# A change to a kernel

A Trainium2 kernel in Tile for eight cores. Each change is traced through the code before it is run; then its result is given, and at the end why.

## The inputs

From the reference program:

~~~python
D_MODEL = 1024
BATCH = 1
SEQ = 1024
DEPTH = 2
N_MIXERS = 2
N_POOL_LAYERS = (DEPTH + 1) // 2
N_MLSTM_LAYERS = DEPTH // 2
POOL_WINDOWS = (2, 4, 8, 16)
N_POOL_GROUPS = len(POOL_WINDOWS)
POOL_GROUP_DIM = D_MODEL // N_POOL_GROUPS
N_HEADS = 4
DV = D_MODEL // N_HEADS
DQK = DV // 2
CHUNK = 64
QK_W = N_HEADS * DQK
V_W = N_HEADS * DV
MLSTM_IN_W = 2 * QK_W + 2 * V_W + 2 * N_HEADS
D_FF = int(math.ceil(8 * D_MODEL / 3 / 256) * 256)
EPS = 1e-6
kernel_name = "hybrid_pool_mlstm_swiglu_trunk"
_drawn_inputs = setup_float32
def setup_float32(seed: int = 0) -> dict:
    key = jax.random.key(0)
    ks = jax.random.split(key, 16)
    f32 = jnp.float32
    nrm = lambda k, shape, s: jax.random.normal(k, shape, f32) * s
    fgate_bias = jnp.linspace(3.0, 6.0, N_HEADS, dtype=f32)
    gate_bias = jnp.concatenate([
        nrm(ks[6], (N_MLSTM_LAYERS, N_HEADS), 0.1),
        fgate_bias[None, :] + nrm(ks[7], (N_MLSTM_LAYERS, N_HEADS), 0.1)], axis=-1)
    return {
        "x": nrm(ks[0], (BATCH, SEQ, D_MODEL), 1.0),
        "pool_norm": 1.0 + nrm(ks[1], (N_POOL_LAYERS, D_MODEL), 0.02),
        "pool_w": nrm(ks[2], (N_POOL_LAYERS, N_POOL_GROUPS, POOL_GROUP_DIM, POOL_GROUP_DIM), POOL_GROUP_DIM ** -0.5),
        "pool_scale": 0.5 + nrm(ks[3], (N_POOL_LAYERS, D_MODEL), 0.05),
        "mlstm_norm": 1.0 + nrm(ks[4], (N_MLSTM_LAYERS, D_MODEL), 0.02),
        "mlstm_w_in": nrm(ks[5], (N_MLSTM_LAYERS, D_MODEL, MLSTM_IN_W), D_MODEL ** -0.5),
        "mlstm_gate_bias": gate_bias,
        "mlstm_head_norm": 1.0 + nrm(ks[8], (N_MLSTM_LAYERS, V_W), 0.02),
        "mlstm_w_out": nrm(ks[9], (N_MLSTM_LAYERS, V_W, D_MODEL), V_W ** -0.5),
        "ffn_norm": 1.0 + nrm(ks[10], (DEPTH, D_MODEL), 0.02),
        "ffn_w_in": nrm(ks[11], (DEPTH, D_MODEL, 2 * D_FF), D_MODEL ** -0.5),
        "ffn_w_out": nrm(ks[12], (DEPTH, D_FF, D_MODEL), D_FF ** -0.5),
        "final_norm": 1.0 + nrm(ks[13], (D_MODEL,), 0.02),
    }
def setup_float32(seed=0):
    import zlib
    import numpy as np
    out = dict(_drawn_inputs(seed))
    spreads = {}
    factors = {'pool_norm': 4.416, 'mlstm_norm': 3.206, 'mlstm_head_norm': 6.903, 'final_norm': 2.741}
    for name, (base, spread) in spreads.items():
        noise = np.random.default_rng([zlib.crc32(name.encode()), seed]).standard_normal(out[name].shape)
        drawn = base * np.exp(spread * noise) if base else spread * noise
        out[name] = __import__('jax').numpy.asarray(drawn.astype(out[name].dtype))
    for name, factor in factors.items():
        out[name] = (out[name] * factor).astype(out[name].dtype)
    return out
def setup_inputs():
    return {k: jnp.asarray(v).astype(jnp.bfloat16) for k, v in setup_float32(0).items()}
~~~

## The kernel

This version passes the check below. Parts that the changes do not touch are left out, as marked.

~~~python
import numpy as np
import ml_dtypes
import concourse.bass as bass
from concourse import mybir
from concourse.libnrt import (
    PhysicalAddress,
    get_dma_mask_from_physical,
    logical_to_physical_core_id,
)
F32 = mybir.dt.float32
BF16 = mybir.dt.bfloat16
ACTF = mybir.ActivationFunctionType
ALU = mybir.AluOpType
AX = mybir.AxisListType
POOL = mybir.EngineType.Pool
D = 1024
KB = 8
T = 256
DFF = 2816
FH = DFF // 2
NF = FH // 128
WINS = (2, 4, 8, 16)
EPS = 1e-6
BIG = 1e30
LNEXP = "natural_log_exp_and_others"
CHUNKS = ((0, 2), (2, 3), (5, 3), (8, 3))
GROUPS = [list(range(8))]
def input_shard_spec():
    return {
        "mlstm_w_out": (None, "hbm", None),
        "mlstm_head_norm": (None, "hbm"),
    }
# ... lines 33 to 51 left out
def _coef_tables():
    tab = np.zeros((4, 16), np.float32)
    for p in range(4):
        for k in range(3):
            j = p ^ (k + 1)
            for k2 in range(3):
                l = p ^ (k2 + 1)
                tab[p, k * 3 + k2] = 1.0 if (j < p and j <= l < p) else 0.0
            tab[p, 9 + k] = 1.0 if j < p else 0.0
            tab[p, 12 + k] = 0.0 if j < p else -BIG
    return tab
def _bounce(phys, dst):
    pa = PhysicalAddress.from_phys(dst)
    return pa, get_dma_mask_from_physical(phys, dst)
def kernel(tc, ins, outs):
# ... lines 67 to 85 left out
    with ExitStack() as es:
        es.enter_context(tc.manual_schedule(engines={mybir.EngineType.PE, mybir.EngineType.Activation, mybir.EngineType.DVE}))
        const = es.enter_context(tc.tile_pool(name="const", bufs=1))
        wpool = es.enter_context(tc.tile_pool(name="wts", bufs=1))
        act_p = es.enter_context(tc.tile_pool(name="acts", bufs=1))
        work = es.enter_context(tc.tile_pool(name="work", bufs=3))
        ps = es.enter_context(tc.tile_pool(name="psum", bufs=1, space=bass.MemoryType.PSUM))
        def bank(dt=F32):
            return ps.tile([128, 512 if dt == F32 else 1024], dt, name="bank", tag="bank", bufs=8)
        SYNC = mybir.DependencyInfo(mybir.DependencyClass.Sync, mybir.DependencyReason.DATA)
        x = ins["x"]
        identb = const.tile([128, 128], BF16, name="identb")
        xh = act_p.tile([128, D], BF16, name="xh", tag="vt")
        xb = act_p.tile([128, 2, D], BF16, name="xb", tag="og")
        band = act_p.tile([128, 4, 144], BF16, name="band", tag="gT")
        band1 = act_p.tile([128, 4, 128], BF16, name="band1", tag="kw")
        bandh = const.tile([128, 4, 16], BF16, name="bandh")
        vrow = const.tile([8, 128], BF16, name="vrow")
        vrowf = const.tile([16, 128], BF16, name="vrowf")
        pw = wpool.tile([128, 4, 2, 256], BF16, name="pw", tag="pw")
        vrow2 = const.tile([12, 128], BF16, name="vrow2")
        vsrc = ((vrow, 0, "pool_norm", 8), (vrowf, 0, "ffn_norm", 16), (vrow2, 0, "mlstm_norm", 8), (vrow2, 8, "mlstm_head_norm", 4))
        def vload(eng, i):
            t_, r0, nm, n = vsrc[i]
            eng.dma_start(t_[r0 : r0 + n, :], ins[nm][:, :].rearrange("l (r c) -> (l r) c", c=128))
        pws = ins["pool_w"][0].rearrange("g (cb p) d -> p g cb d", p=128)
        pws_ = act_p.tile([128, 4, 2, 256], BF16, name="pws", tag="fin")
        sbc = act_p.tile([128, D], BF16, name="sbc", tag="fsb")
        srow = const.tile([1, D], BF16, name="srow")
        ones1 = const.tile([128, 128], BF16, name="ones1")
        nc.vector.memset(ones1[:], 1.0)
        wrm = const.tile([128, 512], BF16, name="wrm")
# ... lines 118 to 134 left out
        def wload(dst, src):
            depth = depth_now[0]
            inst = nc.sync.dma_start(dst, src)
            if len(loads) >= depth:
                tc.add_manual_dep(inst.ins, loads[-depth].ins.name, SYNC, reason="few loads in flight")
            loads.append(inst)
# ... lines 141 to 145 left out
        def load_later(n, after):
            for i in range(n):
                wload(*later.pop(0))
                if i == 0:
                    tc.add_manual_dep(loads[-1].ins, after.ins.name, SYNC, reason="exchange first")
        def load_ffn(l, small_loads=None):
            for c, (b0, nb) in enumerate(CHUNKS):
                n = nb * 128
                tg = wpool.tile([128, KB, n], BF16, name=f"wg{l}{c}", tag=f"wg{c}")
                tu = wpool.tile([128, KB, n], BF16, name=f"wu{l}{c}", tag=f"wu{c}")
# ... lines 156 to 166 left out
            for c, (b0, nb) in enumerate(CHUNKS):
                t_ = wo[l][c] = wpool.tile([128, nb, D], BF16, name=f"wo{l}{c}", tag=f"wo{c}")
# ... lines 169 to 173 left out
        def queue_out1():
            for w in range(2):
                off = par * FH if w == 0 else FH - par * FH
                for c, (b0, nb) in enumerate(CHUNKS):
                    src = w_out[1, bass.ds(off + b0 * 128, nb * 128), bass.ds(par * 512, 512)].rearrange("(fb p) d -> p fb d", p=128)
                    later.append((wo[1][c][:, :, w * 512 : (w + 1) * 512], src))
        wm = ins["mlstm_w_in"]
        wgt = wpool.tile([128, KB, 4], BF16, name="wgt")
        tabs = const.tile([128, 3, 128], F32, name="tabs")
        tri, maskbig, identf = tabs[:, 0, :], tabs[:, 1, :], tabs[:, 2, :]
        gb = const.tile([128, 4], BF16, name="gb")
        coef = const.tile([128, 16], F32, name="coef")
        gfin = const.tile([128, 512], BF16, name="gfin")
        def cols(off, n):
            return wm[0, :, bass.ds(off, n)].rearrange("(kb p) n -> p kb n", p=128)
        def small_loads():
            vload(nc.sync, 2)
            vload(nc.sync, 3)
            nc.sync.dma_start(tabs[:], tab_d[:, :].rearrange("p (a t) -> p a t", a=3))
            nc.sync.dma_start(gb[:, 0:2], ins["mlstm_gate_bias"][0, bass.ds(par * 2, 2)].partition_broadcast(128))
            nc.sync.dma_start(gb[:, 2:4], ins["mlstm_gate_bias"][0, bass.ds(par * 2 + 4, 2)].partition_broadcast(128))
            nc.sync.dma_start(coef[:], coef_d[bass.ds(pr, 1), :].flatten().partition_broadcast(128))
        load_ffn(0, small_loads)
        depth_now[0] = 3
        wkq = wpool.tile([128, KB, 512], BF16, name="wkq", tag="wkq")
        wk, wq = wkq[:, :, 0:256], wkq[:, :, 256:512]
        wvo = wpool.tile([128, KB, 1024], BF16, name="wvo", tag="wvo")
        wv, wog = wvo[:, :, 0:512], wvo[:, :, 512:1024]
        wmo = wpool.tile([128, 4, D], BF16, name="wmo")
# ... lines 203 to 218 left out
        ssq = const.tile([128, 4], F32, name="ssq")
        nc.vector.memset(ssq[:], 1.0)
        epsb = const.tile([128, 1], F32, name="epsb")
        nc.vector.memset(epsb[:], EPS)
        lneps = const.tile([128, 1], F32, name="lneps")
        nc.vector.memset(lneps[:], float(np.log(EPS)))
        ones_d = const.tile([128, 128], BF16, name="ones_d")
        nc.vector.memset(ones_d[:], 1.0 / D)
        ones_h = const.tile([128, 128], BF16, name="ones_h")
        nc.vector.memset(ones_h[:], 1.0 / 256)
        onesf = const.tile([128, 128], F32, name="onesf")
        nc.vector.memset(onesf[:], 1.0)
        zer = const.tile([128, 128], F32, name="zer")
        nc.vector.memset(zer[:], 0.0)
        def keep_warm(n):
            wps = bank()
            for _ in range(n):
                nc.tensor.matmul(wps[:], lhsT=ones1[:], rhs=wrm[:], start=True, stop=True)
        keep_warm(10)
        junk = [act_p.tile([128, 512], BF16, name=f"junk{i}", tag=("yo", "yo1")[i]) for i in range(2)]
        ssv = const.tile([128, 4], F32, name="ssv")
        nc.vector.memset(ssv[:], 1.0)
        rs = const.tile([128, 4], F32, name="rs")
        def ssq_split(src, np_, c):
            nc.scalar.activation(junk[0][0:np_, :], src[:, 0:512], ACTF.Square, accum_out=ssq[0:np_, c : c + 1])
            nc.vector.scalar_tensor_tensor(
                junk[1][0:np_, :], src[:, 512:D], 1.0, src[:, 512:D], op0=ALU.mult, op1=ALU.mult, accum_out=ssv[0:np_, c : c + 1]
            )
        def rstd_small(dst, src):
            nc.scalar.activation(dst, src, ACTF.Ln, scale=1.0 / D, bias=epsb[:])
            nc.scalar.activation(dst, dst, ACTF.Exp, scale=-0.5)
        def transposes(b):
            xp = bank(BF16)
            for j in range(KB):
                nc.tensor.transpose(xp[:, j * 128 : (j + 1) * 128], xb[:, b, j * 128 : (j + 1) * 128], identb[:])
            return xp
# ... lines 255 to 270 left out
        vec = const.tile([128, 24], F32, name="vec")
        vec2 = const.tile([128, 12], F32, name="vec2")
# ... lines 273 to 280 left out
        bs0 = act_p.tile([128, 4, 144], BF16, name="bs0", tag="qI")
        bs1 = const.tile([128, 4, 128], BF16, name="bs1")
        bsh = const.tile([128, 4, 16], BF16, name="bsh")
# ... lines 284 to 287 left out
        g_pool, g_ml, g_f = vec[:, 0:8], vec2[:, 0:8], (vec[:, 8:16], vec[:, 16:24])
        hn = vec2[:, 8:12]
        HS = (slice(0, 128), slice(128, 256))
        ALLT = slice(0, T)
        hT = act_p.tile([128, KB, T], F32, name="hT", tag="hT")
        pooled = act_p.tile([128, KB, T], BF16, name="pooled", tag="sb")
# ... lines 294 to 308 left out
        def square(src, n):
            sq = work.tile([128, 512], BF16, name="sq", tag="sq", bufs=4)
            sq = sq[:, 0 : n * 128].rearrange("p (j t) -> p j t", j=n)
            nc.scalar.activation(sq, src, ACTF.Square)
            return sq
        def norm_mm(sqp, sqs, n0, n1):
            n = n1 - n0
            for jj in range(n):
                nc.tensor.matmul(sqp, lhsT=ones_d[:], rhs=sqs[:, jj, :], start=n0 + jj == 0, stop=n0 + jj == KB - 1)
        def rstd(sqp, n):
            rb = work.tile([128, n], F32, name="rb", tag=f"rb{n}", bufs=2)
            nc.scalar.activation(rb[:], sqp, ACTF.Ln, bias=epsb[:])
            nc.scalar.activation(rb[:], rb[:], ACTF.Exp, scale=-0.5)
            return rb
        def scale_h(xn, gv, rb, hs):
            for j in range(KB):
                nc.vector.scalar_tensor_tensor(
                    xn[:, j, hs], hT[:, j, hs], gv[:, j : j + 1], rb[:], op0=ALU.mult, op1=ALU.mult
                )
        sqs = []
        def pool_mix(g):
# ... lines 330 to 338 left out
            sq = work.tile([128, 512], BF16, name="sq", tag="sq", bufs=4)
# ... lines 340 to 342 left out
            sqs.append(sqv)
        def norm_half(r, hf, xn, gv, between=None):
            sqp = bank()
            for p, (a, b) in enumerate(PCS):
                norm_mm(sqp[:, 0:128], r[p], a, b)
            if between:
                between()
            rb = rstd(sqp[:, 0:128], 128)
            scale_h(xn, gv, rb, HS[hf])
        xn0 = act_p.tile([128, KB, T], BF16, name="xn0", tag="xn")
        a0 = act_p.tile([128, NF, T], BF16, name="a0", tag="ffa")
# ... lines 354 to 369 left out
        def ffn0_act(gu, f):
            sg = work.tile([128, T], F32, name="sg", tag="sg", bufs=2)
            nc.scalar.activation(sg[:], gu[:, 0:T], ACTF.Silu)
            nc.vector.tensor_tensor(a0[:, f, :], gu[:, T : 2 * T], sg[:], op=ALU.mult)
# ... lines 374 to 390 left out
        for hf in range(2):
            scale_h(xn0, g_f[0], rstd(sqp0[hf][:, 0:128], 128), HS[hf])
        gus = {}
        sb = act_p.tile([128, 2, 1024], BF16, name="sb", tag="sb")
        rv0 = act_p.tile([128, 2, 1024], BF16, name="rv0", tag="rv0")
        rv1 = act_p.tile([128, 2, 1024], BF16, name="rv1", tag="rv1")
        rcv = act_p.tile([128, 3, 2, 260], BF16, name="rcv")
        scv = act_p.tile([128, 3, 4], F32, name="scv")
        def pair_send(cc, pieces):
            for arm in tc.SwitchCoreId([POOL], n=128):
                dst = arm.pa.phys ^ 1
                assert dst == logical_to_physical_core_id(arm.logical ^ 1, 0, trn_type="TRN2")
                pa, mask = _bounce(arm.pa.phys, dst)
                inc = bin(mask).count("1")
                for rv_, sd, sem in pieces:
                    sd = sd(arm.logical % 2) if callable(sd) else sd
                    rv_ = rv_(arm.logical % 2) if callable(rv_) else rv_
                    cc.remote_dma(rv_, sd, remote_sem=sem, pid=pa.pnc, routing_id=pa.rid, dma_engine_mask=mask)
            return inc
        def quad_send(cc, pieces):
            for arm in tc.SwitchCoreId([POOL], n=128):
                dsts = [logical_to_physical_core_id(arm.logical ^ (2 * (k + 1)), 0, trn_type="TRN2") for k in range(3)]
                order = sorted(range(3), key=lambda k: bin(get_dma_mask_from_physical(arm.pa.phys, dsts[k])).count("1"))
                masks, taken = {}, 0
                for k in order:
                    m = get_dma_mask_from_physical(arm.pa.phys, dsts[k])
                    free = [e for e in range(16) if (m & ~taken) >> e & 1][:4]
# ... lines 418 to 420 left out
                for src, dst, sem in pieces:
                    transfers = []
                    for k in range(3):
                        pa, _ = _bounce(arm.pa.phys, dsts[k])
                        transfers.append(
                            bass.RemoteDMATransfer(
                                dma_engine_mask=masks[k],
# ... lines 428 to 435 left out
        PCS = ((0, 4), (4, 6), (6, 8))
        def hview(t_, hf, p):
            a, b = PCS[p]
            return t_[:, hf, a * 128 : b * 128]
        gT = act_p.tile([128, 4, T], BF16, name="gT", tag="gT")
        sent = [None]
        def out_half(mm, hf, hooks={}, defer=False):
            hs = HS[hf]
            adds = []
            for a, b in PCS:
                op = bank()
                if mm is None:
                    if a in hooks:
                        hooks[a]()
                    for blk in range(4):
                        for j in range(a, b):
                            nc.tensor.matmul(
                                op[:, (j - a) * 128 : (j - a + 1) * 128],
                                lhsT=wmo[:, blk, j * 128 : (j + 1) * 128],
                                rhs=gT[:, blk, hs],
                                start=blk == 0 and j == a,
                                stop=blk == 3,
                                skip_group_check=True,
                            )
                else:
                    for j in range(a, b):
                        if j in hooks:
                            hooks[j]()
                        mm(j, op[:, (j - a) * 128 : (j - a + 1) * 128], hs)
                n = (b - a) * 128
                if b in hooks and b == KB:
                    hooks[b]()
                sent[0] = nc.scalar.copy(sb[:, hf, a * 128 : b * 128], op[:, 0:n])
                if b == KB and b + 1 in hooks:
                    hooks[b + 1]()
                adds.append((hT[:, a:b, hs], op[:, 0:n].rearrange("p (j t) -> p j t", j=b - a)))
                if a == 0 or b == KB or not defer:
                    for hq, o in adds:
                        nc.vector.tensor_tensor(hq, hq, o, op=ALU.add)
                    adds = []
        def send_half(cc, rv, hf, sems):
            inc = pair_send(cc, [(hview(rv, hf, p), hview(sb, hf, p), sems[hf * 3 + p]) for p in range(3)])
            for p in range(3):
                cc.wait_inc(sems[hf * 3 + p], inc, acquire=[hview(rv, hf, p)])
        r0_add = [None]
        def recv_piece(rv, hf, p, dve=False):
            a, b = PCS[p]
            hq = hT[:, a:b, HS[hf]]
            r0_add[0] = nc.vector.tensor_tensor(hq, hq, hview(rv, hf, p).rearrange("p (j t) -> p j t", j=b - a), op=ALU.add)
            if not dve:
                return square(hq, b - a)
            sq = work.tile([128, 512], BF16, name="sq", tag="sq", bufs=4)
            sq = sq[:, 0 : (b - a) * 128].rearrange("p (j t) -> p j t", j=b - a)
            nc.vector.tensor_tensor(sq, hq, hq, op=ALU.mult)
            return sq
        def recv_half(rv, hf, dve=False):
            return [recv_piece(rv, hf, p, dve and p == 2) for p in range(3)]
        shared = [rv0[:], rv1[:], rcv[:], scv[:]]
        with tc.collective(replica_groups=GROUPS, shared_outs=shared, sems=15, alternate_barrier_sems=True) as cc:
            for f in range(2):
# ... lines 496 to 500 left out
            for f in range(2, NF):
                gus[f] = bank()
                ffn0_mm(gus, (f,), ALLT, False)
                ffn0_act(gus[f], f)
            nc.scalar.preload_act_table_set(LNEXP)
            def mm_ffn0(j, o, hs):
                for c, (b0, nb) in enumerate(CHUNKS):
                    for i in range(nb):
                        f = b0 + i
                        nc.tensor.matmul(
                            o, lhsT=wo[0][c][:, i, j * 128 : (j + 1) * 128], rhs=a0[:, f, hs], start=f == 0, stop=f == NF - 1
                        )
            xm = act_p.tile([128, KB, T], BF16, name="xm", tag="xn")
# ... lines 514 to 527 left out
            gt = work.tile([128, 2, 4], F32, name="gt", bufs=1)
            lf = work.tile([128, 3, 2], F32, name="lf", bufs=1)
            atok = work.tile([128, 2, 2], F32, name="atok", bufs=1)
            Ml = work.tile([128, 2, T], F32, name="Ml", bufs=1)
            kT = act_p.tile([128, 2, T], BF16, name="kT")
            qT = act_p.tile([128, 2, T], BF16, name="qT")
            vt = act_p.tile([128, 2, 512], BF16, name="vt", tag="vt")
            og = act_p.tile([128, 2, 4, 128], F32, name="og", tag="og")
            gps = {}
            def gates_mm(tb, vp=None):
                gp = gps[tb] = bank()
                for k in range(KB):
                    nc.tensor.matmul(gp[:, 0:4], lhsT=xm[:, k, HS[tb]], rhs=wgt[:, k, :], start=k == 0, stop=k == KB - 1)
                    if vp is not None:
                        nc.tensor.matmul(vp[:], lhsT=xm[:, k, HS[tb]], rhs=wv[:, k, :], start=k == 0, stop=k == KB - 1)
            e1 = work.tile([128, 2, 2], F32, name="e1", bufs=1)
            def gates_a(tb):
                nc.vector.tensor_tensor(gt[:, tb, :], gps[tb][:, 0:4], gb[:], op=ALU.add)
                ft = gt[:, tb, 2:4]
                nc.vector.scalar_tensor_tensor(e1[:, tb], ft, -1.0, ft, op0=ALU.mult, op1=ALU.min)
                nc.scalar.activation(e1[:, tb], e1[:, tb], ACTF.Exp)
                nc.scalar.activation(e1[:, tb], e1[:, tb], ACTF.Ln, bias=1.0)
            def gates_b(tb):
                for i in ((2,) if tb else (0, 1)):
                    nc.vector.scalar_tensor_tensor(lf[:, i, :], gt[:, tb, 2:4], 0.0, e1[:, tb], op0=ALU.min, op1=ALU.subtract)
            def v_mm(tb, vp, k0, k1):
                for k in range(k0, k1):
                    nc.tensor.matmul(vp[:], lhsT=xm[:, k, HS[tb]], rhs=wv[:, k, :], start=k == 0, stop=k == KB - 1)
                if k1 == KB:
                    for h in range(2):
                        nc.scalar.copy(vt[:, tb, h * 256 : (h + 1) * 256], vp[:, h * 256 : (h + 1) * 256])
            def cums(tb):
                o = gps[tb][:, 8:10]
                if tb:
                    nc.tensor.matmul(gps[tb][:, 8:14], lhsT=onesf[:], rhs=lf[:].rearrange("p a h -> p (a h)"), start=True, stop=False, skip_group_check=True)
                nc.tensor.matmul(o, lhsT=tri, rhs=lf[:, tb * 2, :], start=tb == 0, stop=True, skip_group_check=True)
                nc.vector.tensor_tensor(atok[:, tb, :], gt[:, tb, 0:2], o, op=ALU.subtract)
                if tb:
                    nc.vector.tensor_reduce(sc[:, 0:2], gps[tb][:, 10:14].rearrange("p (a h) -> p h a", a=2), axis=AX.X, op=ALU.add)
            def bcast_b(tb, bv):
                for h in range(2):
                    if tb:
                        nc.tensor.matmul(bv[:, h, :], lhsT=lf[:, 0, h : h + 1].to_broadcast([128, 128]), rhs=onesf[:], start=True, stop=False)
                    nc.tensor.matmul(bv[:, h, :], lhsT=lf[:, tb * 2, h : h + 1].to_broadcast([128, 128]), rhs=tri, start=tb == 0, stop=True)
            def bcast_a(tb, bv, heads=(0, 1)):
                for h in heads:
                    nc.tensor.matmul(bv[:, h, :], lhsT=atok[:, tb, h : h + 1].to_broadcast([128, 128]), rhs=identf, start=True, stop=True)
            def scan_a(tb, bv, heads=(0, 1)):
                for h in heads:
                    init = Ml[:, h, 127:128] if tb else -BIG
                    nc.vector.tensor_tensor_scan(Ml[:, h, HS[tb]], bv[:, h, :], zer[:], init, op0=ALU.max, op1=ALU.add)
            def halves(bb):
                return bb[:].rearrange("p (a h t) -> p a h t", a=2, h=2)
            def proj_T(w, nb, hs):
                o = bank()
                for b in range(nb):
                    for k in range(KB):
                        nc.tensor.matmul(
                            o[:, b * 128 : (b + 1) * 128], lhsT=w[:, k, b * 128 : (b + 1) * 128], rhs=xm[:, k, hs], start=k == 0, stop=k == KB - 1
                        )
                return o[:, 0 : nb * 128].rearrange("p (b t) -> p b t", b=nb)
            def proj_k(tb):
                o = proj_T(wk, 2, HS[tb])
                nc.vector.tensor_copy(kT[:, :, HS[tb]], o)
            def proj_q(tb):
                o = proj_T(wq, 2, HS[tb])
                nc.scalar.activation(qT[:, :, HS[tb]], o, ACTF.Copy, scale=float(128**-0.5))
            def q_mm(o, b, tb=1):
                for k in range(KB):
                    nc.tensor.matmul(
                        o[:, b * 128 : (b + 1) * 128], lhsT=wq[:, k, b * 128 : (b + 1) * 128], rhs=xm[:, k, HS[tb]], start=k == 0, stop=k == KB - 1, skip_group_check=True
                    )
            def q_out(o, tb):
                nc.scalar.activation(qT[:, :, HS[tb]], o[:, 0:256].rearrange("p (b t) -> p b t", b=2), ACTF.Copy, scale=float(128**-0.5))
            def scale_wmo(b):
                if b:
                    nc.gpsimd.tensor_scalar(wmo[:, b], wmo[:, b], hn[:, b : b + 1], None, op0=ALU.mult)
                else:
                    nc.scalar.activation(wmo[:, b], wmo[:, b], ACTF.Copy, scale=hn[:, b : b + 1])
            def gate_ln(tb):
                nc.scalar.activation(og[:, tb], og[:, tb], ACTF.Ln, bias=1.0)
                nc.scalar.activation(og[:, tb], og[:, tb], ACTF.Exp, scale=-1.0)
            def op_mm(o, tb, b0, b1, k0=0, k1=KB):
                for b in range(b0, b1):
                    for k in range(k0, k1):
                        nc.tensor.matmul(
                            o[:, b * 128 : (b + 1) * 128], lhsT=wog[:, k, b * 128 : (b + 1) * 128], rhs=xm[:, k, HS[tb]], start=k == 0, stop=k == KB - 1, skip_group_check=True
                        )
            sc = act_p.tile([128, 4], F32, name="sc")
# ... lines 617 to 643 left out
            def q_part(k0, k1):
                for k in range(k0, k1):
                    nc.tensor.matmul(
                        qp0[:, 128:256], lhsT=wq[:, k, 128:256], rhs=xm[:, k, HS[0]], start=k == 0, stop=k == KB - 1, skip_group_check=True
                    )
# ... lines 649 to 653 left out
            amx = work.tile([128, 2], F32, name="amx", bufs=1)
# ... lines 655 to 667 left out
            nam = work.tile([128, 2], F32, name="nam", bufs=1)
            nc.vector.tensor_scalar(nam[:], sc[:, 2:4], -1.0, None, op0=ALU.mult)
            wst = work.tile([128, 2, 2], F32, name="wst", bufs=1)
# ... lines 671 to 674 left out
            A0 = work.tile([128, 2, 128], F32, name="A0", bufs=1)
# ... lines 676 to 679 left out
            kw = act_p.tile([128, 2, 2, 128], BF16, name="kw", tag="kw")
# ... lines 681 to 687 left out
            A1 = work.tile([128, 2, 2, 128], F32, name="A1", bufs=1)
            scan_a(1, bav[0], (0,))
            msg = act_p.tile([128, 2, 260], BF16, name="msg")
# ... lines 691 to 708 left out
            gat0 = wpool.tile([128, 2, 8, 131], F32, name="gat0", tag="wvo")
            gat1 = [wpool.tile([128, 8, 131], F32, name="gat10", tag="wkq")]
            a1r = act_p.tile([128, 2, NF, 128], BF16, name="a1r", tag="a1r")
            for t_ in (a1r, gat1[0], gat0):
                ms_ = nc.gpsimd.memset(t_[:], 0.0)
                tc.add_manual_dep(ms_.ins, msg_done.ins.name, SYNC, reason="message first")
            btot = scv[:, :, 0:2].rearrange("p k h -> p h k")
            amax = scv[:, :, 2:4].rearrange("p k h -> p h k")
            e4 = work.tile([128, 2, 4], F32, name="e4", bufs=1)
            pr4 = work.tile([128, 2, 4, 3], F32, name="pr4", bufs=1)
# ... lines 719 to 724 left out
            am4 = work.tile([128, 2, 4], F32, name="am4", bufs=1)
# ... lines 726 to 729 left out
            mprev = work.tile([128, 2], F32, name="mprev", bufs=1)
            nc.vector.tensor_reduce(mprev[:], e4[:], axis=AX.X, op=ALU.max)
            nc.vector.tensor_tensor(e4[:], e4[:], mprev[:].unsqueeze(2).to_broadcast([128, 2, 4]), op=ALU.subtract)
            cf = work.tile([128, 2, 4], F32, name="cf", bufs=1)
            nc.scalar.activation(cf[:], e4[:], ACTF.Exp)
            dn = work.tile([128, 2, T], F32, name="dn", bufs=1)
            dp = work.tile([128, 2, T], F32, name="dp", bufs=1)
            cM = act_p.tile([128, 2, T], BF16, name="cM")
            inter = act_p.tile([128, 2, T], BF16, name="inter")
            qb = act_p.tile([128, 2, T], BF16, name="qb")
            em = work.tile([128, 2, T], F32, name="em", bufs=1)
            qI = act_p.tile([128, 2, 3, T], BF16, name="qI", tag="qI")
            qS = act_p.tile([128, 2, T], BF16, name="qS")
            P0 = act_p.tile([128, 2, 128], BF16, name="P0")
            P1 = act_p.tile([128, 2, 2, 128], BF16, name="P1")
            Ss = {}
            def decay_dp(hf):
                hs = HS[hf]
                eng = nc.gpsimd if hf else nc.vector
                for h in range(2):
                    eng.tensor_scalar(dp[:, h, hs], Ml[:, h, hs], mprev[:, h : h + 1], 0.0, op0=ALU.subtract, op1=ALU.max)
            def decay_in(hf):
                decay_dp(hf)
                nc.scalar.activation(inter[:, :, HS[hf]], dp[:, :, HS[hf]], ACTF.Exp, scale=-1.0)
            def decay_dn(hf, heads=(0, 1)):
                hs = HS[hf]
                for h in heads:
                    nc.vector.tensor_scalar(dn[:, h, hs], Ml[:, h, hs], mprev[:, h : h + 1], 0.0, op0=ALU.subtract, op1=ALU.min)
            def decay(hf):
                decay_dn(hf)
                nc.scalar.activation(cM[:, :, HS[hf]], dn[:, :, HS[hf]], ACTF.Exp)
            def decay_ex(hf):
                nc.scalar.activation(cM[:, :, HS[hf]], dn[:, :, HS[hf]], ACTF.Exp)
                nc.scalar.activation(inter[:, :, HS[hf]], dp[:, :, HS[hf]], ACTF.Exp, scale=-1.0)
            def scale_s(hf):
                hs = HS[hf]
                nc.vector.tensor_tensor(qS[:, :, hs], qT[:, :, hs], cM[:, :, hs], op=ALU.mult)
            def scores(hf):
                hs = HS[hf]
                S = Ss[hf] = bank()
                nb = hf + 1
                for h in range(2):
                    for tb in range(nb):
                        i = h * nb + tb
                        nc.tensor.matmul(S[:, i * 128 : (i + 1) * 128], lhsT=kT[:, h, HS[tb]], rhs=qS[:, h, hs], start=True, stop=True)
            def weigh(hf):
                if hf:
                    nc.vector.tensor_tensor(P1[:].rearrange("p h b t -> p (h b t)"), Ss[1][:], A1[:].rearrange("p h b t -> p (h b t)"), op=ALU.mult)
                else:
                    nc.vector.tensor_tensor(P0[:].rearrange("p h t -> p (h t)"), Ss[0][:, 0:256], A0[:].rearrange("p h t -> p (h t)"), op=ALU.mult)
            def emax_in(hf, bv, heads=(0, 1)):
                hs = HS[hf]
                for h in heads:
                    nc.vector.scalar_tensor_tensor(em[:, h, hs], Ml[:, h, hs], mprev[:, h : h + 1], bv[:, h, :], op0=ALU.max, op1=ALU.add)
            def emax_ex(hf):
                hs = HS[hf]
                nc.scalar.activation(em[:, :, hs], em[:, :, hs], ACTF.Exp, bias=lneps[:], scale=-2.0)
            def scale_k(hf, k0, k1, a0_, a1_, b0=0, b1=0):
                hs = HS[hf]
                for k in range(b0, b1):
                    nc.scalar.activation(qI[:, 0, k, hs], qb[:, 0, hs], ACTF.Copy, scale=cf[:, 0, k : k + 1])
                for k in range(k0, k1):
                    nc.vector.tensor_scalar(qI[:, 0, k, hs], qb[:, 0, hs], cf[:, 0, k : k + 1], None, op0=ALU.mult)
                for k in range(a0_, a1_):
                    nc.scalar.activation(qI[:, 1, k, hs], qb[:, 1, hs], ACTF.Copy, scale=cf[:, 1, k : k + 1])
            def numden(hf):
                hs = HS[hf]
                nds = [bank(), bank()]
                P = lambda h: [P1[:, h, 0, :], P1[:, h, 1, :]] if hf else [P0[:, h, :]]
                for h in range(2):
                    nd = nds[h]
                    for tb, p_ in enumerate(P(h)):
                        for dv in range(2):
                            nc.tensor.matmul(
                                nd[:, dv * 128 : (dv + 1) * 128], lhsT=vt[:, tb, h * 256 + dv * 128 : h * 256 + (dv + 1) * 128], rhs=p_, start=dv + tb == 0, stop=False, skip_group_check=True
                            )
                        nc.tensor.matmul(nd[:, 256:384], lhsT=ones1[:], rhs=p_, start=False, stop=False, skip_group_check=True)
                for h in range(2):
                    nd = nds[h]
                    for k in range(3):
                        q_ = qI[:, h, k, hs]
                        for dv in range(2):
                            nc.tensor.matmul(
                                nd[:, dv * 128 : (dv + 1) * 128], lhsT=rcv[:, k, h, dv * 128 : (dv + 1) * 128], rhs=q_, start=False, stop=k == 2, skip_group_check=True
                            )
                        nc.tensor.matmul(
                            nd[:, 256:384], lhsT=rcv[:, k, h, 256:257].to_broadcast([128, 128]), rhs=q_, start=False, stop=k == 2, skip_group_check=True
                        )
                return nds
            def post_sq(nds, h):
                sqn = work.tile([128, 512], BF16, name="sqn", tag="sq", bufs=4)
                nc.scalar.activation(sqn[:, 0:256], nds[h][:, 0:256], ACTF.Square)
                return sqn
            def post_den(nds, h):
                d2 = work.tile([128, 128], F32, name="d2", tag="d2", bufs=4)
                nc.scalar.activation(d2[:], nds[h][:, 256:384], ACTF.Square, scale=float(EPS**0.5))
                return d2
            def post_ms(ms, sqn, h):
                for dv in range(2):
                    nc.tensor.matmul(
                        ms[:, h * 128 : (h + 1) * 128], lhsT=ones_h[:], rhs=sqn[:, dv * 128 : (dv + 1) * 128], start=dv == 0, stop=dv == 1, skip_group_check=True
                    )
            nos = [work.tile([128, 512], F32, name=f"no{i}", tag=("no", "dn")[i], bufs=1) for i in range(2)]
            def post_max(hf, d2s, h):
                nc.vector.tensor_tensor(d2s[h][:], d2s[h][:], em[:, h, HS[hf]], op=ALU.max)
            def post_no(hf, nds, h):
                nc.vector.tensor_tensor(
                    nos[hf][:, h * 256 : (h + 1) * 256], nds[h][:, 0:256], og[:, hf, h * 2 : h * 2 + 2].rearrange("p b t -> p (b t)"), op=ALU.mult
                )
            def post_r1(d2s, ms, h):
                nc.vector.tensor_tensor(d2s[h][:], d2s[h][:], ms[:, h * 128 : (h + 1) * 128], op=ALU.add)
                nc.scalar.activation(d2s[h][:], d2s[h][:], ACTF.Ln)
            def post_r2(d2s, h):
                nc.scalar.activation(d2s[h][:], d2s[h][:], ACTF.Exp, scale=-0.5)
            def post_r(d2s, ms):
                for h in range(2):
                    post_r1(d2s, ms, h)
                for h in range(2):
                    post_r2(d2s, h)
            def post_c(hf, d2s, heads=(0, 1)):
                for h in heads:
                    nc.vector.tensor_tensor(
                        gT[:, h * 2 : h * 2 + 2, HS[hf]],
                        nos[hf][:, h * 256 : (h + 1) * 256].rearrange("p (v t) -> p v t", v=2),
                        d2s[h][:].unsqueeze(1).to_broadcast([128, 2, 128]),
                        op=ALU.mult,
                    )
            decay(0)
# ... lines 858 to 862 left out
            emax_in(0, halves(bb0)[:, 0], (0,))
            nc.vector.tensor_tensor(qb[:, :, HS[0]], qT[:, :, HS[0]], inter[:, :, HS[0]], op=ALU.mult)
            weigh(0)
            scale_k(0, 0, 3, 0, 3)
            emax_in(0, halves(bb0)[:, 0], (1,))
            emax_ex(0)
            nd0 = numden(0)
            scan_a(1, bav[1], (1,))
            def a1_args(h, tb):
                if tb:
                    nc.vector.scalar_tensor_tensor(A1[:, h, 1, :], Ml[:, h, HS[1]], atok[:, 1, h : h + 1], maskbig, op0=ALU.subtract, op1=ALU.max)
                else:
                    nc.gpsimd.tensor_scalar(A1[:, h, 0, :], Ml[:, h, HS[1]], atok[:, 0, h : h + 1], 0.0, op0=ALU.subtract, op1=ALU.max)
            sq0 = [None, None]
            d20 = [None, None]
            ms0 = [bank(), bank()]
            for h in range(2):
# ... lines 880 to 899 left out
            post_c(0, d20, (1,))
            nc.scalar.activation(inter[:, :, HS[1]], dp[:, :, HS[1]], ACTF.Exp, scale=-1.0)
            decay(1)
            nc.scalar.activation(A1[:], A1[:], ACTF.Exp, scale=-1.0)
            nc.vector.tensor_tensor(qb[:, :, HS[1]], qT[:, :, HS[1]], inter[:, :, HS[1]], op=ALU.mult)
            scale_k(1, 0, 2, 0, 0)
            scale_s(1)
            scale_k(1, 2, 3, 0, 0)
            op1 = op1b[:].rearrange("p (b t) -> p b t", b=4)
            xn1 = act_p.tile([128, KB, T], BF16, name="xn1", tag="xn")
            out_half(None, 0, {8: lambda: scores(1), 9: lambda: weigh(1)}, True)
            send_half(cc, rv1, 0, cc.sems[6:12])
            scale_k(1, 0, 0, 0, 3)
            bb1 = bank()
            bcast_b(1, halves(bb1)[:, 0])
            nd1 = numden(1)
            r0 = recv_half(rv1, 0, True)
            emax_in(1, halves(bb1)[:, 0])
            ms1 = bank()
            norm_half(r0, 0, xn1, g_f[1])
            sq1 = [post_sq(nd1, h) for h in range(2)]
            load_later(5, r0_add[0])
            hb = wpool.tile([128, 4, T], BF16, name="hb", tag="pw")
            nc.gpsimd.tensor_copy(hb[:, :, HS[0]], hT[:, bass.ds(par * 4, 4), HS[0]])
            FS = list(range(0, NF, 2))
            a1 = act_p.tile([128, 2, NF, 128], BF16, name="a1", tag="ffa")
            def in_mm(tb, f0):
                gu = bank()
                n = min(2, NF - f0)
                for k in range(KB):
                    for f in range(f0, f0 + n):
                        c, i = fblk[f]
                        for half in range(2):
                            o = gu[:, half * 256 + (f - f0) * 128 : half * 256 + (f - f0 + 1) * 128]
                            nc.tensor.matmul(
                                o,
                                lhsT=wi[1][c][half][:, k, i * 128 : (i + 1) * 128],
                                rhs=xn1[:, k, HS[tb]],
                                start=k == 0 and half == 0 and f == f0,
                                stop=k == KB - 1,
                                skip_group_check=True,
                            )
                return gu, n
            def in_act(tb, f0, gu, n):
                sg = work.tile([128, T], F32, name="sg", tag="sg", bufs=2)
                nc.scalar.activation(sg[:, 0 : n * 128], gu[:, 0 : n * 128], ACTF.Silu)
                v = lambda ap: ap.rearrange("p (a t) -> p a t", a=n)
                nc.vector.tensor_tensor(a1[:, tb, f0 : f0 + n, :], v(gu[:, 256 : 256 + n * 128]), v(sg[:, 0 : n * 128]), op=ALU.mult)
            g0 = in_mm(0, 0)
            nc.scalar.activation(og[:, 1], op1, ACTF.Exp, scale=-1.0)
            emax_ex(1)
            d21 = [post_den(nd1, h) for h in range(2)]
            gate_ln(1)
            for h in range(2):
# ... lines 954 to 956 left out
            for h in range(2):
                post_no(1, nd1, h)
            post_c(1, d21)
            g1 = in_mm(0, 2)
            out_half(None, 1)
            send_half(cc, rv1, 1, cc.sems[6:12])
            load_later(len(later), sent[0])
            in_act(0, 0, *g0)
            in_act(0, 2, *g1)
        gat1.append(act_p.tile([128, 8, 131], F32, name="gat11", tag="og"))
        nc.gpsimd.memset(gat1[1][:], 0.0)
        gat = [[gat0[:, 0], gat0[:, 1]], [gat1[0][:], gat1[1][:]]]
        fy = act_p.tile([128, 2, 2, 131], F32, name="fy")
        nc.gpsimd.memset(fy[:, 0, 1, 130:131], 0.0)
        fout = act_p.tile([128, 4, D], BF16, name="fout", tag="hT")
        fss = work.tile([128, 2, 4], F32, name="fss", bufs=1)
        PIECES = ((0, 4), (4, 8), (8, NF))
        def a_send(cc, tb, i):
            f0, f1 = PIECES[i]
            sem = cc.sems[tb * 3 + i]
            inc = pair_send(cc, [(a1r[:, tb, f0:f1, :], a1[:, tb, f0:f1, :], sem)])
            cc.wait_inc(sem, inc, acquire=[a1r[:, tb, f0:f1, :]])
        def fo_view(fo, tb, q, c0, c1):
            if tb and q:
                return fo[q + c0 // 128][:, 0 : c1 - c0]
            return fo[q][:, c0:c1]
        def out_res(tb, fo):
            for q in range(2):
                for jj in range(2):
                    nc.tensor.matmul(
                        fo_view(fo, tb, q, jj * 128, (jj + 1) * 128),
                        lhsT=hb[:, q * 2 + jj, HS[tb]],
                        rhs=identb[:],
                        start=jj == 0 or (tb == 1 and q == 1),
                        stop=False,
                        skip_group_check=True,
                    )
        def out_mm(tb, fo, w, q, src, c0=0, c1=256):
            for f, (c, i) in enumerate(fblk):
                nc.tensor.matmul(
                    fo_view(fo, tb, q, c0, c1),
                    lhsT=src[:, tb, f, :],
                    rhs=wo[1][c][:, i, w * 512 + q * 256 + c0 : w * 512 + q * 256 + c1],
                    start=False,
                    stop=w == 1 and f == NF - 1,
                    skip_group_check=True,
                )
        def evict(tb, fo, q, c0=0, c1=256):
            junk = work.tile([128, 512], BF16, name="fsq", tag="sq", bufs=4)
            o = fo_view(fo, tb, q, c0, c1)
            col = 128 + q + c0 // 128
            nc.scalar.activation(junk[:, 0 : c1 - c0], o, ACTF.Square, accum_out=fy[:, tb, 1, col : col + 1])
            nc.vector.tensor_tensor(fy[:, tb, q, c0 // 2 : c1 // 2].bitcast(BF16), o, gfin[:, q * 256 + c0 : q * 256 + c1], op=ALU.mult)
# ... lines 1010 to 1022 left out
        def g_wait(cc, tb):
            for arm in tc.SwitchCoreId([POOL], n=512):
                if arm.logical % 8 == 0:
                    cc.wait_inc(cc.sems[6 + tb], 8 * 2 * 8, acquire=[gat0[:]] if tb == 0 else [gat1[0][:], gat1[1][:]])
        def final(tb):
            g = [gat[tb][q][:, :, 0:128].bitcast(BF16).rearrange("p (s w) c -> p s w c", w=2) for q in range(2)]
# ... lines 1029 to 1053 left out
            def out_block(tb):
                fo = [bank() for _ in range(2 + tb)]
                parts = [[(0, 256)], [(0, 128), (128, 256)] if tb else [(0, 256)]]
                out_res(tb, fo)
                for q in range(2):
                    for c0, c1 in parts[q]:
                        out_mm(tb, fo, 0, q, a1, c0, c1)
                for q in range(2):
                    for c0, c1 in parts[q]:
                        out_mm(tb, fo, 1, q, a1r, c0, c1)
                        evict(tb, fo, q, c0, c1)
                g_send(cc, tb)
# ... lines 1066 to 1077 left out
~~~

## The check

Each version is built for the chip and then run in the instruction-level simulator with its race detector on. The run must end, and the outputs must be finite and agree with the reference within bounds. A version can fail by a data race, a semaphore race, a deadlock, NaN or inf, wrong values, a read of memory that it has not written, or a refusal by the build. The simulator fills memory that was never written with NaN and refuses most reads of bytes that still belong to an earlier tile. Tile gives a tile its slot at its first write; tiles of one tag take their slots in the order in which the code first writes them, while other ready work may be reordered; a deadlock over slots is found when the kernel is built.

## Change 1, to the kernel above

~~~diff
--- before.py
+++ after.py
@@ -444,16 +444,19 @@
             adds = []
             for a, b in PCS:
                 op = bank()
+                ops = [op]
                 if mm is None:
+                    if b - a == 4:
+                        ops.append(bank())
                     if a in hooks:
                         hooks[a]()
                     for blk in range(4):
                         for j in range(a, b):
                             nc.tensor.matmul(
-                                op[:, (j - a) * 128 : (j - a + 1) * 128],
+                                ops[(j - a) // 2][:, (j - a) % 2 * 128 : ((j - a) % 2 + 1) * 128],
                                 lhsT=wmo[:, blk, j * 128 : (j + 1) * 128],
                                 rhs=gT[:, blk, hs],
-                                start=blk == 0 and j == a,
+                                start=blk == 0 and (j - a) % 2 == 0,
                                 stop=blk == 3,
                                 skip_group_check=True,
                             )
@@ -465,10 +468,14 @@
                 n = (b - a) * 128
                 if b in hooks and b == KB:
                     hooks[b]()
-                sent[0] = nc.scalar.copy(sb[:, hf, a * 128 : b * 128], op[:, 0:n])
+                w = n // len(ops)
+                for i, o in enumerate(ops):
+                    sent[0] = nc.scalar.copy(sb[:, hf, a * 128 + i * w : a * 128 + (i + 1) * w], o[:, 0:w])
                 if b == KB and b + 1 in hooks:
                     hooks[b + 1]()
-                adds.append((hT[:, a:b, hs], op[:, 0:n].rearrange("p (j t) -> p j t", j=b - a)))
+                jw = w // 128
+                for i, o in enumerate(ops):
+                    adds.append((hT[:, a + i * jw : a + (i + 1) * jw, hs], o[:, 0:w].rearrange("p (j t) -> p j t", j=jw)))
                 if a == 0 or b == KB or not defer:
                     for hq, o in adds:
                         nc.vector.tensor_tensor(hq, hq, o, op=ALU.add)
@@ -792,30 +799,35 @@
                     nc.vector.tensor_scalar(qI[:, 0, k, hs], qb[:, 0, hs], cf[:, 0, k : k + 1], None, op0=ALU.mult)
                 for k in range(a0_, a1_):
                     nc.scalar.activation(qI[:, 1, k, hs], qb[:, 1, hs], ACTF.Copy, scale=cf[:, 1, k : k + 1])
-            def numden(hf):
-                hs = HS[hf]
+            def numden(hf, state_first=False):
                 nds = [bank(), bank()]
+                order = (nd_state, nd_local) if state_first else (nd_local, nd_state)
+                order[0](hf, nds, True, False)
+                if not state_first:
+                    order[1](hf, nds, False, True)
+                return nds
+            def nd_local(hf, nds, first, last):
                 P = lambda h: [P1[:, h, 0, :], P1[:, h, 1, :]] if hf else [P0[:, h, :]]
                 for h in range(2):
-                    nd = nds[h]
                     for tb, p_ in enumerate(P(h)):
+                        end = last and tb == hf
                         for dv in range(2):
                             nc.tensor.matmul(
-                                nd[:, dv * 128 : (dv + 1) * 128], lhsT=vt[:, tb, h * 256 + dv * 128 : h * 256 + (dv + 1) * 128], rhs=p_, start=dv + tb == 0, stop=False, skip_group_check=True
+                                nds[h][:, dv * 128 : (dv + 1) * 128], lhsT=vt[:, tb, h * 256 + dv * 128 : h * 256 + (dv + 1) * 128], rhs=p_, start=first and dv + tb == 0, stop=end, skip_group_check=True
                             )
-                        nc.tensor.matmul(nd[:, 256:384], lhsT=ones1[:], rhs=p_, start=False, stop=False, skip_group_check=True)
+                        nc.tensor.matmul(nds[h][:, 256:384], lhsT=ones1[:], rhs=p_, start=False, stop=end, skip_group_check=True)
+            def nd_state(hf, nds, first, last):
                 for h in range(2):
-                    nd = nds[h]
                     for k in range(3):
-                        q_ = qI[:, h, k, hs]
+                        q_ = qI[:, h, k, HS[hf]]
+                        end = last and k == 2
                         for dv in range(2):
                             nc.tensor.matmul(
-                                nd[:, dv * 128 : (dv + 1) * 128], lhsT=rcv[:, k, h, dv * 128 : (dv + 1) * 128], rhs=q_, start=False, stop=k == 2, skip_group_check=True
+                                nds[h][:, dv * 128 : (dv + 1) * 128], lhsT=rcv[:, k, h, dv * 128 : (dv + 1) * 128], rhs=q_, start=first and dv + k == 0, stop=end, skip_group_check=True
                             )
                         nc.tensor.matmul(
-                            nd[:, 256:384], lhsT=rcv[:, k, h, 256:257].to_broadcast([128, 128]), rhs=q_, start=False, stop=k == 2, skip_group_check=True
+                            nds[h][:, 256:384], lhsT=rcv[:, k, h, 256:257].to_broadcast([128, 128]), rhs=q_, start=False, stop=end, skip_group_check=True
                         )
-                return nds
             def post_sq(nds, h):
                 sqn = work.tile([128, 512], BF16, name="sqn", tag="sq", bufs=4)
                 nc.scalar.activation(sqn[:, 0:256], nds[h][:, 0:256], ACTF.Square)
@@ -900,23 +912,30 @@
             post_c(0, d20, (1,))
             nc.scalar.activation(inter[:, :, HS[1]], dp[:, :, HS[1]], ACTF.Exp, scale=-1.0)
             decay(1)
-            nc.scalar.activation(A1[:], A1[:], ACTF.Exp, scale=-1.0)
             nc.vector.tensor_tensor(qb[:, :, HS[1]], qT[:, :, HS[1]], inter[:, :, HS[1]], op=ALU.mult)
-            scale_k(1, 0, 2, 0, 0)
+            scale_k(1, 0, 2, 2, 3)
             scale_s(1)
             scale_k(1, 2, 3, 0, 0)
+            for k in range(2):
+                nc.vector.tensor_scalar(qI[:, 1, k, HS[1]], qb[:, 1, HS[1]], cf[:, 1, k : k + 1], None, op0=ALU.mult)
             op1 = op1b[:].rearrange("p (b t) -> p b t", b=4)
             xn1 = act_p.tile([128, KB, T], BF16, name="xn1", tag="xn")
-            out_half(None, 0, {8: lambda: scores(1), 9: lambda: weigh(1)}, True)
+            out_half(None, 0)
             send_half(cc, rv1, 0, cc.sems[6:12])
-            scale_k(1, 0, 0, 0, 3)
+            nd1 = numden(1, True)
+            scores(1)
             bb1 = bank()
             bcast_b(1, halves(bb1)[:, 0])
-            nd1 = numden(1)
+            nc.scalar.activation(A1[:], A1[:], ACTF.Exp, scale=-1.0)
+            nc.scalar.activation(og[:, 1], op1, ACTF.Exp, scale=-1.0)
             r0 = recv_half(rv1, 0, True)
-            emax_in(1, halves(bb1)[:, 0])
             ms1 = bank()
-            norm_half(r0, 0, xn1, g_f[1])
+            def local1():
+                weigh(1)
+                nd_local(1, nd1, False, True)
+                emax_in(1, halves(bb1)[:, 0], (0,))
+            norm_half(r0, 0, xn1, g_f[1], local1)
+            emax_in(1, halves(bb1)[:, 0], (1,))
             sq1 = [post_sq(nd1, h) for h in range(2)]
             load_later(5, r0_add[0])
             hb = wpool.tile([128, 4, T], BF16, name="hb", tag="pw")
@@ -946,7 +965,6 @@
                 v = lambda ap: ap.rearrange("p (a t) -> p a t", a=n)
                 nc.vector.tensor_tensor(a1[:, tb, f0 : f0 + n, :], v(gu[:, 256 : 256 + n * 128]), v(sg[:, 0 : n * 128]), op=ALU.mult)
             g0 = in_mm(0, 0)
-            nc.scalar.activation(og[:, 1], op1, ACTF.Exp, scale=-1.0)
             emax_ex(1)
             d21 = [post_den(nd1, h) for h in range(2)]
             gate_ln(1)
~~~

### Trace

1. The diff, hunk by hunk.
 - `out_half`: with `mm is None`, the four-block piece uses two tiles of tag "bank"; the matmul columns, `start`, the `sb` copies and the `hT` adds are re-indexed.
 - `numden`: split into `nd_local` (`vt`, `ones1`, P) and `nd_state` (`rcv`, `qI`), with an optional state-first order that leaves the local part to the caller.
 - Schedule before `send_half`: the `A1` Exp is moved later; `qI` head 1 is written earlier, by ScalarE (k=2) and VectorE (k=0,1); the hooks and `defer` are dropped.
 - Schedule after it: `numden(1, True)`, `scores(1)`, `bb1`, the two Exps, `recv_half`, then `norm_half` with `local1`; `emax_in` is split by head.
 - The `og[:, 1]` Exp is removed from after `in_mm(0, 0)`.

2. `out_half` indices. Piece (0,4): `(j - a) // 2` gives 0,0,1,1 and the columns are 0, 128, 0, 128. Pieces (4,6) and (6,8): the index is 0,0, so the single-tile list suffices. The copies use `w = 512 // 2 = 256`, so `sb` receives columns 0:256 and 256:512; the short pieces use w = 256 at 512 and 768. The adds use jw = 2, giving `hT` blocks 0:2, 2:4, 4:6 and 6:8. With `mm` given, `ops` has one entry, w = n and jw = b - a, so the first mixer's output is as before. All 1024 columns are covered once.

3. Does each new bank begin its sum cleanly? `start=blk == 0 and (j - a) % 2 == 0` fires for j=0 on tile 0 and j=2 on tile 1. The Trainium skill's PSUM page says a first_mm matmul clears the whole bank's bits over the quadrants it writes, and later matmuls without it overwrite where bits are clear. At blk 0, j=1 and j=3 therefore overwrite, and blk 1 to 3 accumulate. A start on j=2 would harm j=0 only if they shared a bank, and they do not.

4. `numden(0)`. The order is (local, state): `nd_local(0, nds, True, False)` starts at tb=0, dv=0 for each head; dv=1 and columns 256:384 find clear bits. `nd_state(0, nds, False, True)` never starts and stops at k=2. This is the old sequence. Both helpers are defined before `nd0 = numden(0)` executes, although below `numden` in the text, so the names resolve.

5. `numden(1, True)`. `nd_state(1, nds, True, False)` starts where dv + k = 0, once per head bank. At k=0, dv=1 and the 256:384 group overwrite; k=1 and 2 add. Only the state part runs. Later `nd_local(1, nd1, False, True)` has no start, adds tb=0 and tb=1, and ends at tb == 1. Is it run exactly once? `norm_half` calls `between()` once, so yes. No other matmul targets these two banks between the parts: `scores`, `bb1` and `sqp` are separate tiles.

6. Are all six `qI` slices for HS[1] written before `nd_state` reads them? `scale_k(1, 0, 2, 2, 3)` writes head 0 k=0,1 and head 1 k=2. `scale_k(1, 2, 3, 0, 0)` writes head 0 k=2. The loop `for k in range(2)` writes head 1 k=0,1. Six of six, all after `qb[:, :, HS[1]]`. The scalar `cf[:, 1, k : k + 1]` is the same [128,1] fp32 operand form as in `scale_k`, and all its operands lie in SBUF.

7. Does `weigh(1)` still see an exponentiated `A1` and finished scores? `scores(1)` reads `qS`, written by `scale_s(1)`, and `kT`. The `A1` Exp now precedes `recv_half` in the text, and `weigh(1)` comes inside `local1`, after both. It writes P1, which `nd_local` reads next. The read-after-write edges follow that order, with Tile making the semaphores. The removed hooks leave no second use of `scores` or `weigh`.

8. `og[:, 1]`: could the moved Exp precede part of its matmul? Printed lines between the definition of `op1` and the old position contain no `op_mm` into `op1b`; its producers are in omitted lines above that definition. The next use, `gate_ln(1)`, remains after. Reading `op1b` earlier only frees its bank earlier.

9. Bank slots, eight. At the new point: `op1b` 1, out_half 2+1+1 = 4 (total 5), nd1 2 (7), S (8), bb1 (9). Does bb1 wait on something behind it? It can take the first out_half tile, released by a ScalarE copy and a VectorE add. Both are in `out_half`, ahead of the remote receive in their streams; with `defer` gone the adds come after each piece. Earlier tiles such as nd0 and ms0 likely have their consumers above, in lines 880 to 899, which are omitted. Next sqp: op1b and all four out_half banks become free by work already ahead of it, leaving nd1, S and bb1. So bb1 and sqp get slots. At `out_half(None, 1)`, g0 and g1 stay live until the in_act calls afterwards: 2 + 4 = 6, with nd1 and ms1 consumed before it and S and bb1 done. No ninth permanent holder.

10. A cycle through the in-order engines? TensorE: state, scores, bcast, norm_mm, local, then in_mm. ScalarE: A1 Exp, og Exp, squares, then rstd. VectorE: receive adds and the third square, weigh, emax head 0, scale_h, emax head 1. norm_mm needs squares, weigh needs scores and A1, nd_local needs weigh, and rstd needs norm_mm only. Every edge points backwards in the text. The remote wait depends on the peer's `sb` copies, which precede all of this on the peer.

11. `send_half` piece 0 now has two producers, both copies into `hview(sb, 0, 0)`; the overlap gives dependencies on both, and both are ScalarE writes. Increments and waits on `cc.sems[6:12]` are untouched. `sent[0]` is the last copy of (6,8), as before.

12. Does `norm_half` with `between` disturb `sq` slots? r0 holds three of four; the two `post_sq` tiles come after norm_mm, so the fifth waits for r0[0] to be consumed, which is already ahead on TensorE. `emax_in` writes both heads of em HS[1] before `emax_ex(1)`, and bb1 is not rewritten meanwhile. `post_sq` and `post_den` read nd1 after `nd_local`.

13. Correction to step 9: "after each piece" includes the TensorE side, where the next piece needs its own tile, and a free one exists once nd0, ms0 and bb0 are drained; the finding is unchanged. PSUM sharing of ScalarE copy and VectorE add on one bank is serialised by the bank tracker.

14. Weighing. No step ended in a fault. The riskiest new access is the nd1 bank pair held open across scores, bb1 and sqp; it is closed by `start=first and dv + k == 0` followed by `nd_local(1, nd1, False, True)`. The remaining risk is slot pressure with omitted lines above. The forecast is a pass.

Verdict before the run: it passes the check (chance of passing: 90 in 100).

### Result

The version passed the check.

## Why change 1 passed

A near version read memory that it had not written, or went out of bounds:

~~~text
concourse.bass_interp.WorkerFailure: Worker process crashed during simulation: 1 (exit code 1), 2 (exit code 1), 3 (exit code 1), 4 (exit code 1), 5 (exit code 1), 6 (exit code 1), 7 (exit code 1), 8 (exit code 1)
Worker 1 raised RuntimeError: Attempt to read data for sbuf tensor qb_2368 (id: 134) accessed memory that's uninitialized
(The other workers' errors are in this exception's `raised`, and on stderr.)
~~~

From that version to this one:

~~~diff
--- before.py
+++ after.py
@@ -913,7 +913,6 @@
             nc.scalar.activation(inter[:, :, HS[1]], dp[:, :, HS[1]], ACTF.Exp, scale=-1.0)
             decay(1)
-            scale_k(1, 0, 0, 2, 3)
             nc.vector.tensor_tensor(qb[:, :, HS[1]], qT[:, :, HS[1]], inter[:, :, HS[1]], op=ALU.mult)
-            scale_k(1, 0, 2, 0, 0)
+            scale_k(1, 0, 2, 2, 3)
             scale_s(1)
             scale_k(1, 2, 3, 0, 0)
~~~

The change writes head 1 of `qI` for HS[1] earlier, and ScalarE reads `qb[:, 1, HS[1]]` to do it. The easiest break was the order between that read and the one line that fills this half: `nc.vector.tensor_tensor(qb[:, :, HS[1]], qT[:, :, HS[1]], inter[:, :, HS[1]], op=ALU.mult)`. Here `scale_k(1, 0, 2, 2, 3)` stands after it, as do `scale_k(1, 2, 3, 0, 0)` and the loop for k=0,1, so Tile sees a read after a write and makes ScalarE wait for VectorE.

The near version called `scale_k(1, 0, 0, 2, 3)` before the multiply. `a0_, a1_` = 2, 3 makes that call read `qb[:, 1, hs]` for hs = HS[1], of which only HS[0] had been written; with no earlier writer there was nothing to wait for. Its message, "sbuf tensor qb_2368 (id: 134) accessed memory that's uninitialized", names that tensor. The rule comes from the check: a version can fail by a read of memory that it has not written. Dependencies follow the order of the code, so the read must stand below the write.

The split sum holds because `start=first and dv + k == 0` starts each `nd1` bank once, and `nd_local(1, nd1, False, True)` adds without starting, before `post_sq` and `post_den` read it.

On a chip. No chip run of this version is shown, and a pass in the simulator leaves that open.

The trace in hindsight. The forecast was right. Step 6 decided it: it counted six `qI` slices and placed all of them after the `qb` write, the order that the near version broke. Step 5 closed the split accumulation.

Step 2 is false in "the first mixer's output is as before": the only printed function that fits `mm` is `mm_ffn0`, which multiplies `wo[0]` with `a0`, so that branch makes the first feed-forward layer's output. That the branch is unchanged holds. 

Steps 8 and 9 rested partly on left-out lines (the producers of `op1b`, lines 880 to 899); the pass settles for the build and the simulator that the slots suffice and that the `og` Exp has its input.

To carry over. When scaled copies of a tile are moved earlier, find the line that writes exactly the slice they read, here `qb[:, :, HS[1]]`, and check that every moved read stands below it in the code.
